# A change to a kernel

A Trainium2 kernel in raw Bass. Each change is traced through the code before it is run; then its result is given, and at the end why.

## The inputs

From the reference program:

~~~python
D_MODEL = 1024
BATCH = 1
SEQ = 512
DEPTH = 1
CTX_LEN = 256
GRID_W = 64
HY_WIDTH = 512
HY_BANDS = 16
HY_EMB = 2 * HY_BANDS + 1
HY_FILTER_ORDER = 64
HY_DECAY_TARGET = 1e-2
HY_DECAY_SHORT = 0.3
HY_DECAY_LONG = 1.5
RW_HEADS = 8
RW_HEAD = 64
RW_WIDTH = RW_HEADS * RW_HEAD
LORA_W = 64
LORA_A = 64
LORA_G = 128
RW_LN_EPS = 64e-5
SCAN_DIRECTIONS = (False, True)
HY_COLS = 3 * HY_WIDTH
RW_COLS = 3 * RW_WIDTH + LORA_W + LORA_A + LORA_G
GATE_COLS = 2 * D_MODEL
IN_COLS = HY_COLS + RW_COLS + GATE_COLS
RW_SPLITS = (RW_WIDTH, 2 * RW_WIDTH, 3 * RW_WIDTH, 3 * RW_WIDTH + LORA_W, 3 * RW_WIDTH + LORA_W + LORA_A)
STATE_LO = RW_WIDTH
STATE_HI = 3 * RW_WIDTH + LORA_W + LORA_A
N_EXPERTS = 16
D_EXPERT = 2048
EC_CAPACITY = 2
NORM_EPS = 1e-6
DEPTH_2 = 2
CHUNK = 64
N_MIXERS = 2
N_HEADS = 16
HEAD_DIM = D_MODEL // N_HEADS
IDX_HEADS = 8
IDX_DIM = 64
TOPK_MAX = 256
Q_BLOCK = 128
ROPE_THETA = 10000.0
SSM_GROUP = 16
N_GROUPS = D_MODEL // SSM_GROUP
SSM_STATE = 64
def setup_inputs(seed=0):
    out = dict(first_inputs(seed))
    for name, value in second_inputs(seed + 1).items():
        if name != "x":
            out[name + "_2"] = value
    return out
def setup_inputs(seed=0):
    import zlib
    import numpy as np
    out = dict(_drawn_inputs(seed))
    spreads = {}
    factors = {'hy_ffn_b1': 3.422,
     'hy_freq': 3.239,
     'rw_ln_b': 3.473,
     'norm_mix_2': 8.0,
     'norm_ffn_2': 6.951,
     'attn_q_gain_2': 8.0,
     'attn_k_gain_2': 8.0,
     'ssm_a_re_2': 64.0,
     'ssm_a_im_2': 39.192,
     'ssm_log_dt_2': 47.376,
     'ssm_b_re_2': 51.28,
     'ssm_b_im_2': 53.08,
     'ssm_c_re_2': 51.896,
     'ssm_c_im_2': 56.672,
     'ffn_conv_b_2': 7.473}
    for name, (base, spread) in spreads.items():
        noise = np.random.default_rng([zlib.crc32(name.encode()), seed]).standard_normal(out[name].shape)
        drawn = base * np.exp(spread * noise) if base else spread * noise
        out[name] = jnp.asarray(drawn.astype(out[name].dtype))
    for name, factor in factors.items():
        out[name] = (out[name] * factor).astype(out[name].dtype)
    return out
~~~

## The kernel

This version passes the check below. Parts that the changes do not touch are left out, as marked.

~~~python
import math
from contextlib import ExitStack, contextmanager
import numpy as np
import concourse.bass as bass
import concourse.mybir as mybir
F32 = mybir.dt.float32
I32 = mybir.dt.int32
ALU = mybir.AluOpType
ACT = mybir.ActivationFunctionType
AX = mybir.AxisListType
P = 128
D = 1024
DT = D // P
L = 512
LT = L // P
# ... lines 16 to 24 left out
N_EXP = 16
# ... lines 26 to 31 left out
HD = 64
IDX_HEADS = 8
# ... lines 34 to 46 left out
def stage(nc, *names):
    sems = [nc.alloc_semaphore(nc_name(nc, n)) for n in names]
    with nc.Block(no_gpsimd_drain=True) as block:
        yield (block, *sems)
    nc.clear_and_free_semaphores(sems)
    nc.all_engine_barrier()
# ... lines 53 to 100 left out
    eye = np.eye(P)
# ... lines 102 to 190 left out
        def sb(name, shape, dt=F32):
            return ctx.enter_context(sbuf(nc, name, shape, dt))
# ... lines 193 to 195 left out
        self.cols = sb("cols", [P, COL_TILES * P])
# ... lines 197 to 199 left out
        self.ps = ctx.enter_context(nc.psum_tensor("banks", [P, 8, 512], F32))
        self.result_stored = nc.alloc_semaphore("result_stored")
        self.ring = WeightRing(nc, ctx, weight_chunks(I))
    def sq(self, name):
        return self.square[:, SQ[name], :]
# ... lines 205 to 212 left out
        def _(sync):
            sync.dma_start(k.square[:], I["k_square"]).then_inc(consts_landed, 16)
            sync.dma_start(k.misc[:], I["k_misc"]).then_inc(consts_landed, 16)
            sync.dma_start(k.x[:], I["x"][0].rearrange("(t p) n -> p t n", p=P)).then_inc(consts_landed, 16)
            k.ring.load_ahead(sync, 0)
            sync.wait_ge(consts_landed, 48)
# ... lines 219 to 234 left out
        def _(pe):
            pe.wait_ge(consts_landed, 48)
            pe.wait_ge(rows_landed, 16 * n_loads[0])
            for t in range(COL_TILES):
                pe.transpose(k.ps[:, t // 4, (t % 4) * P:(t % 4) * P + P], prow[:, t, :], k.sq("eye")).then_inc(turned, 1)
        @block.vector
        def _(dve):
            dve.memset(prow[:], 0.0).then_inc(rows_cleared, 1)
            dve.wait_ge(turned, COL_TILES)
            for t in range(COL_TILES):
                dve.tensor_copy(k.cols[:, t * P:t * P + P], k.ps[:, t // 4, (t % 4) * P:(t % 4) * P + P]).then_inc(columns, 1)
class Modulation:
    def __init__(self, nc, ctx, n, n_buf=4):
        sb = lambda name, shape: ctx.enter_context(sbuf(nc, name, shape, F32))
# ... lines 249 to 255 left out
            def _(sync):
                k.ring.load_ahead(sync, 0)
            @block.vector
            def _(dve):
                dve.memset(self.silu[:], 0.0).then_inc(cleared, 1)
            @block.scalar
            def _(act):
                act.wait_ge(cleared, 1)
                for i, name in enumerate(names):
                    act.activation(self.silu[:, :, i], k.col(name, 0, 8), ACT.Silu).then_inc(silu_done, 1)
    def products(self, pe, k, chunk, bank):
        w = k.ring.chunk(chunk).rearrange("p (k n) -> p k n", k=8)
        for kt in range(DT):
# ... lines 269 to 275 left out
    def finish(self, k, out, bias_name, bias0):
# ... lines 277 to 279 left out
            def _(sync):
                k.ring.load_ahead(sync, 0)
            @block.tensor
            def _(pe):
                for i in range(n):
                    for q in range(4):
                        mm = pe.matmul(k.ps[:, i, 0:48], self.tiles[:, i, q, :], k.sq("eye")[0:48, 0:48], start=q == 0, stop=q == 3)
                mm.then_inc(turned, 1)
            @block.vector
            def _(dve):
                dve.wait_ge(turned, 1)
                for i in range(n):
                    dve.tensor_tensor(out[:, :, i] if n > 1 else out, k.ps[:, i, 0:48], k.col(bias_name, bias0, 48),
                                      ALU.add).then_inc(added, 1)
# ... lines 294 to 300 left out
            def _(sync):
                k.ring.load_ahead(sync, n_chunks)
            @block.tensor
            def _(pe):
                for j in range(n_chunks):
                    k.ring.wait(pe, j)
                    if j >= 4:
                        pe.wait_ge(copied, j - 3)
                    M.products(pe, k, j, j % 4).then_inc(products, 1)
# ... lines 310 to 324 left out
def normed_columns(k, src, nt, scale, shift, out, xn=None, raw=None, col0=0):
    nc = k.nc
    with ExitStack() as ctx:
        sb = lambda name, shape: ctx.enter_context(sbuf(nc, name, shape, F32))
# ... lines 329 to 331 left out
        block, squares, root, rstd, xready, turned, evac_a, evac_v, chained = ctx.enter_context(
            stage(nc, "squares", "root", "rstd", "xready", "turned", "evac_a", "evac_v", "chained"))
        @block.sync
        def _(sync):
            k.ring.load_ahead(sync, 0)
        @block.scalar
        def _(act):
# ... lines 339 to 344 left out
            if out is not None:
                for j in range(1, DT, 2):
                    act.wait_ge(turned, j + 1)
                    act.activation(out[:, j, col0:col0 + nt * P], k.ps[:, j, 0:nt * P], ACT.Identity,
                                   bias=shift[:, j:j + 1], scale=scale[:, j:j + 1]).then_inc(evac_a, 1)
# ... lines 350 to 365 left out
            def _(pe):
                pe.wait_ge(xready, nt)
                for j in range(DT):
                    for t in range(nt):
                        mm = pe.transpose(k.ps[:, j, t * P:t * P + P], xn[:, t, j * P:j * P + P], k.sq("eye"))
                    mm.then_inc(turned, 1)
# ... lines 372 to 377 left out
def project_with_shifts(k, hT, tiles, taps, bias, dst, dst_ctx, ctx_tiles, n_chunks):
    nc = k.nc
    with stage(nc, "products", "middle", "sums", "sums_linked") as (block, products, middle, sums, linked):
        @block.sync
        def _(sync):
            k.ring.load_ahead(sync, n_chunks)
# ... lines 384 to 402 left out
        def _(act):
            for i in range(tiles):
# ... lines 405 to 408 left out
                ins = act.activation(dst(i), k.ps[:, b, :], ACT.Identity, scale=taps[:, tiles + i:tiles + i + 1],
                                     bias=bias[:, i:i + 1] if bias is not None else 0.0)
                if i in ctx_tiles:
                    ins = act.activation(dst_ctx(i), k.ps[:, b + 1, 0:CTX], ACT.Identity,
                                         scale=taps[:, tiles + i:tiles + i + 1],
                                         bias=bias[:, i:i + 1] if bias is not None else 0.0)
                ins.then_inc(middle, 1)
        @block.vector
        def _(dve):
            link = Chain(dve, linked)
            for i in range(tiles):
                b = 2 * (i % 4)
                dve.wait_ge(middle, i + 1)
                before, after = taps[:, i:i + 1], taps[:, 2 * tiles + i:2 * tiles + i + 1]
                shifted_sum(dve, link, dst(i), k.ps[:, b, :], before, after)
                if i in ctx_tiles:
                    shifted_sum(dve, link, dst_ctx(i), k.ps[:, b + 1, 0:CTX], before, after)
                dve.sem_inc(sums, 1)
# ... lines 427 to 431 left out
        def _(sync):
            k.ring.load_ahead(sync, 0)
# ... lines 434 to 457 left out
        sb = lambda name, shape: ctx.enter_context(sbuf(nc, name, shape, F32))
# ... lines 459 to 470 left out
        block, loads, pe_done, act_done, dve_done, linked, z_done = ctx.enter_context(stage(nc, *names))
        LOADS = 16 * 8
        @block.sync
        def _(sync):
            for dst, src in ((feat[:], I["k_feat"]), (w1[:], I["hy_ffn_w1"][0]), (w2[:], I["hy_ffn_w2"][0]),
                             (w3[:], I["hy_ffn_w3"][0])):
                sync.dma_start(dst, src).then_inc(loads, 16)
            for i, name in enumerate(("hy_ffn_b1", "hy_ffn_b2", "hy_freq")):
                sync.dma_start(fcol[:, i:i + 1], I[name][0].rearrange("(p o) -> p o", o=1)).then_inc(loads, 16)
            sync.wait_ge(loads, 16 * 7)
            k.ring.load_ahead(sync, 3)
# ... lines 482 to 611 left out
        def _(sync):
            for d in range(2):
                sync.dma_start(B.lora[0:64, d, :], I["rw_w_up"][0, d]).then_inc(loads, 16)
                sync.dma_start(B.lora[64:128, d, :], I["rw_a_up"][0, d]).then_inc(loads, 16)
            sync.dma_start(B.gup[:], I["rw_g_up"][0]).then_inc(loads, 16)
            sync.wait_ge(loads, 80)
            k.ring.load_ahead(sync, 0)
# ... lines 619 to 665 left out
def rwkv_step(k, B, d, at, latent, M, m0):
# ... lines 667 to 684 left out
    W = B.work
    tile = lambda name: W[name][:, 0:512].rearrange("p (j t) -> p j t", j=4)
    head = lambda name, g, j: W[name][:, (4 * g + j) * P:(4 * g + j + 1) * P]
    group = lambda name, g: W[name][:, 512 * g:512 * g + 512].rearrange("p (j t) -> p j t", j=4)
    bank = lambda b: k.ps[:, b, :].rearrange("p (j t) -> p j t", j=4)
    with stage(nc, "pe_done", "act_done", "dve_done", "pool_done", "spread") as \
            (block, pe_done, act_done, dve_done, pool_done, spread_done):
        @block.sync
        def _(sync):
            k.ring.load_ahead(sync, 2)
            for c in range(2):
                sync.wait_ge(act_done, act_n[("mod", c)])
                for dma in M.spread(sync, m0 % 12 + c, c):
                    dma.then_inc(spread_done, 16)
            sync.wait_ge(spread_done, 128)
# ... lines 700 to 736 left out
                            mm = pe.transpose(k.ps[:, 6 + c, j * P:j * P + P], tile(source)[:, j, :], k.sq("eye"))
# ... lines 738 to 819 left out
        def _(dve):
# ... lines 821 to 852 left out
            for i, (name, _, _) in enumerate(mats):
# ... lines 854 to 856 left out
                for g in range(2):
                    src = bank((2 * i + g) % 6)
                    dve.wait_ge(pe_done, pe_n[(name, g)])
                    if name == "L":
                        ev(("L", g), dve.tensor_tensor(group("L", g), src, bcast(k.sq(strict), 4), ALU.mult))
# ... lines 862 to 874 left out
            for l in range(6):
# ... lines 876 to 879 left out
                for g in range(2):
                    dve.wait_ge(pe_done, pe_n[("X", l, g)])
# ... lines 882 to 901 left out
def rwkv_finish(k, B, out):
# ... lines 903 to 906 left out
    with stage(nc, "pe_done", "act_done", "dve_done") as (block, pe_done, act_done, dve_done):
        @block.sync
        def _(sync):
            k.ring.load_ahead(sync, 0)
        @block.tensor
        def _(pe):
            for j in range(4):
                if j:
                    pe.wait_ge(dve_done, dve_n[("out", j - 1)])
                pe.matmul(k.ps[:, 0, :], k.sq("blocks"), B.y[:, j, :], start=True, stop=True).then_inc(pe_done, 1)
                pe.wait_ge(dve_done, dve_n[("square", j)])
                pe.matmul(k.ps[:, 1, :], k.sq("blocks"), t1[:, 0:512], start=True, stop=True).then_inc(pe_done, 1)
                pe.wait_ge(dve_done, dve_n[("rks", j)])
                pe.matmul(k.ps[:, 2, :], k.sq("blocks"), t2[:, 0:512], start=True, stop=True).then_inc(pe_done, 1)
                pe.matmul(k.ps[:, 3, :], B.gup[:, j * P:j * P + P], B.lg[:], start=True, stop=True).then_inc(pe_done, 1)
        @block.scalar
        def _(act):
            for j in range(4):
                act.wait_ge(dve_done, dve_n[("var", j)])
                act.activation(t3[:, 512:1024], t3[:, 0:512], ACT.Sqrt).then_inc(act_done, 1)
# ... lines 927 to 950 left out
                ev(("add", j), dve.tensor_tensor(y, y, t2[:, 512:1024], ALU.add))
# ... lines 952 to 954 left out
        sb = lambda name, shape: ctx.enter_context(sbuf(nc, name, shape, F32))
# ... lines 956 to 959 left out
        sb = lambda name, shape: ctx.enter_context(sbuf(nc, name, shape, F32))
# ... lines 961 to 965 left out
        sb = lambda name, n: ctx.enter_context(sbuf(nc, "w_" + name, [P, n], F32))
# ... lines 967 to 991 left out
def rw_projection(k, hT, B):
    def dst(i):
# ... lines 994 to 1003 left out
def load_rows(k, dst, src):
    with stage(k.nc, "landed") as (block, landed):
        @block.sync
        def _(sync):
            sync.dma_start(dst, src.rearrange("(t p) n -> p t n", p=P)).then_inc(landed, 16)
            k.ring.load_ahead(sync, 0)
            sync.wait_ge(landed, 16)
# ... lines 1011 to 1015 left out
        def _(sync):
            k.ring.load_ahead(sync, 8)
# ... lines 1018 to 1037 left out
        def _(act):
            for i in range(DT):
                act.wait_ge(products, i + 1)
                if i % 2:
                    act.sem_inc(k.ring.used, 2)
                if i >= 2:
                    act.wait_ge(mixed_done, i - 1)
                b = 4 * (i % 2)
                act.activation(gates[:, i % 2, :, :], k.ps[:, b:b + 2, :], ACT.Sigmoid).then_inc(gated, 1)
        @block.vector
        def _(dve):
            link = Chain(dve, linked)
            for i in range(DT):
                dve.wait_ge(gated, i + 1)
                g, b = gates[:, i % 2, :, :], 4 * (i % 2)
                link(dve.tensor_tensor(g, g, k.ps[:, b + 2:b + 4, :], ALU.mult))
                dve.tensor_tensor(mixed[:, i, :], g[:, 0, :], g[:, 1, :], ALU.add).then_inc(mixed_done, 1)
    k.ring.done(8)
def row_from_columns(k, cols, row):
    nc = k.nc
    with sbuf(nc, "diagonals", [P, DT, P], F32) as diag, stage(nc, "diag_done", "products", "copied") as \
            (block, diag_done, products, copied):
        @block.sync
        def _(sync):
            k.ring.load_ahead(sync, 0)
        @block.vector
        def _(dve):
            for j in range(DT):
                dve.tensor_scalar(diag[:, j, :], k.sq("eye"), cols[:, j:j + 1], None, ALU.mult).then_inc(diag_done, 1)
        @block.tensor
        def _(pe):
            for j in range(DT):
                pe.wait_ge(diag_done, j + 1)
                pe.matmul(k.ps[:, j // 4, (j % 4) * P:(j % 4) * P + P], k.sq("ones"), diag[:, j, :], start=True,
                          stop=True).then_inc(products, 1)
        @block.scalar
        def _(act):
            act.wait_ge(products, DT)
            act.activation(row.rearrange("p (b n) -> p b n", b=2), k.ps[:, 0:2, :], ACT.Copy).then_inc(copied, 1)
def back_to_residual(k, left, right, kts, row, norm):
# ... lines 1078 to 1081 left out
    with sbuf(nc, "update", [P, 2, D], F32) as upd, sbuf(nc, "norm_cols", [P, 4, 4], F32) as ss, \
            stage(nc, "products", "squared", "mean", "rooted", "linked") as (block, products, squared, mean, rooted, linked):
        @block.sync
        def _(sync):
            k.ring.load_ahead(sync, n_chunks)
        @block.tensor
        def _(pe):
            kt = 0
            for c, n_rows in enumerate(kts):
# ... lines 1091 to 1093 left out
                for r in range(n_rows):
                    src = w[:, r, :] if from_ring else right(kt)
# ... lines 1096 to 1107 left out
        def _(act):
            if norm:
                wait_products(act)
                for t in range(LT):
                    if t >= 2:
                        act.wait_ge(squared, t - 1)
                    act.activation(upd[:, t % 2, :], k.ps[:, 2 * t:2 * t + 2, :].rearrange("p b n -> p (b n)"), ACT.Square,
                                   accum_out=ss[:, 0, t:t + 1]).then_inc(squared, 1)
                act.wait_ge(mean, 1)
                act.activation(ss[:, 2, :], ss[:, 1, :], ACT.Sqrt).then_inc(rooted, 1)
        @block.vector
        def _(dve):
            link = Chain(dve, linked)
            wait_products(dve)
            if norm:
                dve.wait_ge(squared, LT)
                dve.tensor_scalar(ss[:, 1, :], ss[:, 0, :], 1.0 / D, EPS, ALU.mult, ALU.add).then_inc(mean, 1)
                dve.wait_ge(rooted, 1)
                link(dve.reciprocal(ss[:, 3, :], ss[:, 2, :]))
            for t in range(LT):
                src = k.ps[:, 2 * t:2 * t + 2, :].rearrange("p b n -> p (b n)")
# ... lines 1129 to 1135 left out
def route(k, h2T, xn, scale, shift, pick, iota, xeT, PT):
    nc, I = k.nc, k.I
    with ExitStack() as ctx:
        sb = lambda name, shape: ctx.enter_context(sbuf(nc, name, shape, F32))
# ... lines 1140 to 1149 left out
        def _(sync):
            sync.dma_start(wr[:], I["router_w"][0].rearrange("(k p) n -> p k n", p=P)).then_inc(loads, 16)
            k.ring.load_ahead(sync, 0)
            sync.wait_ge(loads, 16)
        @block.tensor
        def _(pe):
# ... lines 1156 to 1163 left out
            mm.then_inc(turned, 1)
# ... lines 1165 to 1184 left out
        def _(act):
            for t in range(LT):
                act.wait_ge(maxed, t + 1)
                act.activation(aff[:, t, :], k.ps[:, t, 0:N_EXP], ACT.Exp, bias=sm[:, 0, t:t + 1],
                               accum_out=sm[:, 1, t:t + 1]).then_inc(exps, 1)
            act.wait_ge(turned, 1)
            act.activation(affT[:], k.ps[0:N_EXP, 4, :], ACT.Copy).then_inc(copied, 1)
            for c in range(PAIRS):
# ... lines 1193 to 1195 left out
                act.activation(gate[:, c % 2, :], k.ps[:, 2 * (c % 2) + 1, :], ACT.Copy).then_inc(gate_done, 1)
            for i in range(DT):
                act.wait_ge(gathered, i + 1)
                b = 4 + 2 * (i % 2)
                act.activation(xeT[:, i, :].rearrange("p (b n) -> p b n", b=2), k.ps[:, b:b + 2, :], ACT.Identity,
                               bias=shift[:, i:i + 1], scale=scale[:, i:i + 1]).then_inc(evac, 1)
        @block.vector
        def _(dve):
            link = Chain(dve, linked)
            link(dve.memset(ones[:], 1.0))
            for t in range(LT):
                dve.wait_ge(logits, t + 1)
                dve.tensor_reduce(sm[:, 0, t:t + 1], k.ps[:, t, 0:N_EXP], AX.X, ALU.max, negate=True).then_inc(maxed, 1)
# ... lines 1209 to 1211 left out
            dve.wait_ge(turned, 1)
            dve.wait_ge(copied, 1)
# ... lines 1214 to 1230 left out
def experts(k, xeT, ye):
    nc = k.nc
    with ExitStack() as ctx:
        sb = lambda name, shape: ctx.enter_context(sbuf(nc, name, shape, F32))
        gate, hid, hidT = sb("silu", [P, 2, 512]), sb("hid", [P, 2 * 512]), sb("hid_T", [P, 8, P])
        block, silu_done, hid_done, turned, hidT_done, y_done = ctx.enter_context(
            stage(nc, "silu_done", "hid_done", "turned", "hidT_done", "y_done"))
        taken = k.ring.taken
        first = [12 * e - 4 * (e > 0) for e in range(N_EXP)]
# ... lines 1240 to 1242 left out
        def _(sync):
            k.ring.load_ahead(sync, 12 * N_EXP)
        @block.tensor
        def _(pe):
# ... lines 1247 to 1273 left out
            def turn(e):
# ... lines 1275 to 1277 left out
                for c in range(4):
# ... lines 1279 to 1282 left out
                    if c % 2:
                        mm.then_inc(turned, 1)
# ... lines 1285 to 1296 left out
        def _(act):
            def store(e):
                act.wait_ge(k.ring.used, taken + down_first[e] + 4)
                p0 = 64 * (e % 2)
# ... lines 1301 to 1303 left out
            for e in range(N_EXP):
                act.wait_ge(k.ring.used, taken + first[e] + 4)
# ... lines 1306 to 1312 left out
        def _(dve):
            for e in range(N_EXP):
                dve.wait_ge(silu_done, e + 1)
                dve.wait_ge(k.ring.used, taken + w3_end[e])
                if e:
                    dve.wait_ge(turned, 2 * e)
                dve.tensor_tensor(hid[:].rearrange("p (b n) -> p b n", b=2), gate[:], k.ps[:, 2:4, :], ALU.mult).then_inc(hid_done, 1)
                for i in range(2):
                    dve.wait_ge(turned, 2 * e + i + 1)
# ... lines 1322 to 1360 left out
def load_small(k, pairs):
    with stage(k.nc, "landed") as (block, landed):
        @block.sync
        def _(sync):
            for dst, src in pairs:
                sync.dma_start(dst, src).then_inc(landed, 16)
            k.ring.load_ahead(sync, 0)
            sync.wait_ge(landed, 16 * len(pairs))
def rope_tables(k, pos_i, cos, sin, iota=None):
    nc = k.nc
    with sbuf(nc, "angle", [P, L], F32) as ang, sbuf(nc, "turns", [P, L], F32) as tmp, \
            stage(nc, "angles", "linked", "tables") as (block, angles, linked, tables):
        @block.sync
        def _(sync):
            k.ring.load_ahead(sync, 0)
        @block.vector
        def _(dve):
            link = Chain(dve, linked)
            link(dve.tensor_copy(ang[:], pos_i[:]))
            link(dve.tensor_scalar(ang[:], ang[:], k.misc[:, 0:1], None, ALU.mult))
            wrapped_sine(dve, None, link, ang[:], sin[:], tmp[:])
            quarter_turn(dve, link, sin[:], cos[:], tmp[:])
            dve.sem_inc(angles, 1)
        @block.scalar
        def _(act):
            act.wait_ge(angles, 1)
            act.activation(sin[:], sin[:], ACT.Sin)
            act.activation(cos[:], cos[:], ACT.Sin).then_inc(tables, 1)
# ... lines 1389 to 1393 left out
def attention_projections(k, hT, qT, kT, v, qi, ki, wi):
# ... lines 1395 to 1397 left out
    with stage(nc, "products", "copied") as (block, products, copied):
        @block.sync
        def _(sync):
            k.ring.load_ahead(sync, 8)
        @block.tensor
        def _(pe):
            for n, job in enumerate(jobs):
                b = n % 8
                if n >= 8:
                    pe.wait_ge(copied, n - 7)
# ... lines 1408 to 1435 left out
        def _(act):
            for n, job in enumerate(jobs):
# ... lines 1438 to 1440 left out
                src = k.ps[:, n % 8, :]
                if job[0] == "wi":
                    act.activation(wi[:], src[:, 0:32].rearrange("p (t h) -> p t h", t=4), ACT.Copy, scale=IDX_HEADS ** -0.5).then_inc(copied, 1)
                    continue
                dst = {"q": lambda: qT[:, job[1], :], "k": lambda: kT[:, job[1], :], "qi": lambda: qi[:, job[1], :],
                       "v": lambda: v[:, job[2], 512 * job[1]:512 * job[1] + 512], "ki": lambda: ki[:]}[job[0]]()
                act.activation(dst, src, ACT.Copy).then_inc(copied, 1)
    k.ring.done(8)
def norm_and_rope(k, tiles, cos, sin):
    nc = k.nc
    N = len(tiles)
    with ExitStack() as ctx:
        sb = lambda name, shape: ctx.enter_context(sbuf(nc, name, shape, F32))
        sqr, rms, tmp, eps = sb("squares", [P, 2, L]), sb("rms", [P, 2, L]), sb("rotated", [P, L]), sb("eps", [P, 1])
        block, squared, summed, rooted, ready, rotated, linked, done, eps_set = ctx.enter_context(
            stage(nc, "squared", "summed", "rooted", "ready", "rotated", "linked", "done", "eps_set"))
        @block.sync
        def _(sync):
            k.ring.load_ahead(sync, 0)
        @block.scalar
        def _(act):
            act.wait_ge(eps_set, 1)
            def square(i):
                if i >= 2:
                    act.wait_ge(summed, i - 1)
                act.activation(sqr[:, i % 2, :], tiles[i][0], ACT.Square).then_inc(squared, 1)
            square(0)
            for i in range(N):
                if i + 1 < N:
                    square(i + 1)
                act.wait_ge(summed, i + 1)
                if i >= 2:
                    act.wait_ge(ready, i - 1)
                act.activation(rms[:, i % 2, :], k.ps[:, i % 2, :], ACT.Sqrt, scale=1.0 / HD, bias=eps[:, 0:1]).then_inc(rooted, 1)
        @block.tensor
        def _(pe):
            def total(i):
# ... lines 1478 to 1480 left out
                pe.matmul(k.ps[:, i % 2, :], k.sq("blocks"), sqr[:, i % 2, :], start=True, stop=True).then_inc(summed, 1)
            total(0)
            for i in range(N):
                if i + 1 < N:
# ... lines 1485 to 1488 left out
                pe.matmul(k.ps[:, 2 + i % 2, :], k.sq("rot"), tiles[i][0], start=True, stop=True).then_inc(rotated, 1)
        @block.vector
        def _(dve):
            link = Chain(dve, linked)
            dve.memset(eps[:], EPS).then_inc(eps_set, 1)
            def normalise(i):
                x, gain = tiles[i]
                dve.wait_ge(rooted, i + 1)
                if gain is not None:
                    link(dve.reciprocal(rms[:, i % 2, :], rms[:, i % 2, :]))
# ... lines 1499 to 1501 left out
            for i, (x, _) in enumerate(tiles):
                if i + 1 < N:
# ... lines 1504 to 1509 left out
def index_masks(k, qi, ki, wi, mask):
    nc = k.nc
    units = [(b, h) for b in range(1, LT) for h in range(IDX_HEADS)]
    with ExitStack() as ctx:
        sb = lambda name, shape: ctx.enter_context(sbuf(nc, name, shape, F32))
        relu, score, top8 = sb("relu", [P, 2, L]), sb("score", [P, L]), sb("top8", [P, 8])
        block, logits, rectified, added, linked = ctx.enter_context(stage(nc, "logits", "rectified", "added", "linked"))
        @block.sync
        def _(sync):
            k.ring.load_ahead(sync, 0)
        @block.tensor
        def _(pe):
            for n, (b, h) in enumerate(units):
                if n >= 4:
                    pe.wait_ge(rectified, n - 3)
                p0 = 64 * (h % 2)
                pe.matmul(k.ps[:, n % 4, 0:(b + 1) * P], qi[p0:p0 + 64, h // 2, b * P:b * P + P], ki[p0:p0 + 64, 0:(b + 1) * P],
                          start=True, stop=True).then_inc(logits, 1)
        @block.scalar
        def _(act):
            for n, (b, h) in enumerate(units):
                act.wait_ge(logits, n + 1)
                if n >= 2:
                    act.wait_ge(added, n - 1)
                act.activation(relu[:, n % 2, 0:(b + 1) * P], k.ps[:, n % 4, 0:(b + 1) * P], ACT.Relu, scale=HD ** -0.5).then_inc(rectified, 1)
        @block.vector
        def _(dve):
            link = Chain(dve, linked)
            link(dve.memset(mask[:, 0, :], 0.0))
            link(dve.tensor_scalar(mask[:, 0, 64:P], mask[:, 0, 64:P], k.misc[:, 5:6], None, ALU.add))
            for n, (b, h) in enumerate(units):
                w = (b + 1) * P
                dve.wait_ge(rectified, n + 1)
                src = relu[:, n % 2, 0:w]
                if h == 0:
                    link(dve.tensor_scalar(score[:, 0:w], src, wi[:, b, h:h + 1], None, ALU.mult))
                else:
                    link(dve.scalar_tensor_tensor(out=score[:, 0:w], in0=src, scalar=wi[:, b, h:h + 1], in1=score[:, 0:w],
                                                  op0=ALU.mult, op1=ALU.add))
                dve.sem_inc(added, 1)
                if h == IDX_HEADS - 1:
                    link(dve.tensor_scalar(score[:, w - 64:w], score[:, w - 64:w], k.misc[:, 5:6], None, ALU.add))
                    for _ in range(TOPK // 8):
                        link(dve.max(top8[:], score[:, 0:w]))
# ... lines 1554 to 1569 stand in the diff
        @block.tensor
# ... lines 1571 to 1669 stand in the diff
                                 sb1("ki", [P, L]))
            wi, mask, gains = sb1("wi", [P, LT, IDX_HEADS]), sb1("mask", [P, LT, L]), sb1("gains", [P, 2])
            cos, sin, pos_i = sb1("cos", [P, L]), sb1("sin", [P, L]), sb1("positions", [P, L], I32)
            col = lambda name: I[name][0].rearrange("(p o) -> p o", o=1)
            load_small(k, [(pos_i[:], I["positions_2"].to_broadcast([P, L])), (gains[0:64, 0:1], col("attn_q_gain_2")),
                           (gains[64:128, 0:1], col("attn_q_gain_2")), (gains[0:64, 1:2], col("attn_k_gain_2")),
                           (gains[64:128, 1:2], col("attn_k_gain_2"))])
            rope_tables(k, pos_i, cos, sin)
            attention_projections(k, hT, qT, kT, v, qi, ki, wi)
            tiles = [(qi[:, i, :], None) for i in range(4)] + [(ki[:], None)]
# ... lines 1680 to 1688 stand in the diff
    with sbuf(nc, "ffn_act", [P, FF_T, L], F32) as out:
        with sbuf(nc, "conv", [P, 2, 2, L], F32) as conv, sbuf(nc, "silu", [P, 2, L], F32) as silu, \
                stage(nc, "products", "middle", "conved", "gated", "linked", "out_done") as \
                (block, products, middle, conved, gated, linked, out_done):
            tap = lambda i, c, s: k.col("ffn_conv_w_2", 132 * layer + 44 * s + 22 * c + i)
            @block.sync
            def _(sync):
                k.ring.load_ahead(sync, 11)
            @block.tensor
            def _(pe):
                for i in range(FF_T):
                    j, m, b = i // 2, i % 2, 2 * (i % 4)
                    if m == 0:
                        k.ring.wait(pe, j)
                    w = k.ring.chunk(j).rearrange("p (c k n) -> p c k n", c=2, k=8)
                    if i >= 4:
                        pe.wait_ge(conved, i - 3)
                    for c in range(2):
                        for kt in range(8):
                            mm = pe.matmul(k.ps[:, b + c, :], w[:, c, kt, m * P:m * P + P], hT[:, kt, :], start=kt == 0, stop=kt == 7)
                    mm.then_inc(products, 1)
            @block.scalar
            def _(act):
# ... lines 1712 to 1716 left out
                for i in range(FF_T):
# ... lines 1718 to 1723 left out
                    for c in range(2):
                        ins = act.activation(conv[:, i % 2, c, :], k.ps[:, b + c, :], ACT.Identity, scale=tap(i, c, 2),
                                             bias=k.col("ffn_conv_b_2", 44 * layer + 22 * c + i))
# ... lines 1727 to 1752 left out
def second_layers(k, which=(0, 1)):
    nc = k.nc
    for i in which:
        mod = k.mod2[:, i, :]
        with sbuf(nc, "scales", [P, 16], F32) as sc, sbuf(nc, "gain_row", [P, D], F32) as row, \
                sbuf(nc, "h_T", [P, DT, L], F32) as hT:
            with stage(nc, "scaled") as (block, scaled):
                @block.vector
                def _(dve):
                    for c, name in ((0, "norm_mix_2"), (1, "norm_ffn_2")):
                        dve.scalar_tensor_tensor(out=sc[:, 8 * c:8 * c + 8], in0=mod[:, 24 * c + 8:24 * c + 16], scalar=1.0,
                                                 in1=k.col(name, 8 * i, 8), op0=ALU.add, op1=ALU.mult).then_inc(scaled, 1)
# ... lines 1765 to 1775 left out
ST = D // SSM_C * SSM_P // P
def s5_factors(k, fac, BT, CT):
    nc, I = k.nc, k.I
    with ExitStack() as ctx:
        sb = lambda name, shape: ctx.enter_context(sbuf(nc, name, shape, F32))
# ... lines 1781 to 1784 left out
        cols = sb("coefs", [P, 6, ST])
        bre, bim, t3, bb = sb("b_re", [P, ST, SSM_C]), sb("b_im", [P, ST, SSM_C]), sb("b_tmp", [P, ST, SSM_C]), sb("bb", [P, 2, ST, SSM_C])
        craw, cx = sb("c_raw", [P, 2, DT, SSM_P]), sb("c_by_parity", [P, 2, DT, P])
        bx = sb("b_wide", [P, 2, 2, 4, P])
        block, loads, waved, waves, linked, small_done, turned, cols_done, cx_done, ct_turned, ct_done, bx_done, bt_turned, bt_done = \
            ctx.enter_context(stage(nc, "loads", "waved", "waves", "linked", "small_done", "turned", "cols_done", "cx_done",
                                    "ct_turned", "ct_done", "bx_done", "bt_turned", "bt_done"))
        @block.sync
        def _(sync):
            for i, name in enumerate(("ssm_a_re_2", "ssm_a_im_2")):
                sync.dma_start(raw[:, i, :].rearrange("t (g p) -> t g p", g=2), I[name][0].rearrange("(t g) p -> t g p", g=2)).then_inc(loads, 16)
            sync.dma_start(ldt[:], I["ssm_log_dt_2"][0].rearrange("(t g) -> t g", g=2)).then_inc(loads, 16)
            for dst, name in ((bre, "ssm_b_re_2"), (bim, "ssm_b_im_2")):
                for g in range(2):
                    sync.dma_start(dst[64 * g:64 * g + 64, :, :], I[name][0].rearrange("(t g) p c -> g p t c", g=2)[g]).then_inc(loads, 16)
            for i, name in enumerate(("ssm_c_re_2", "ssm_c_im_2")):
                sync.dma_start(craw[:, i, :, :], I[name][0].rearrange("(i g) c p -> (g c) i p", g=8)).then_inc(loads, 16)
            k.ring.load_ahead(sync, 0)
            sync.wait_ge(loads, 16 * 9)
        @block.scalar
        def _(act):
            act.wait_ge(loads, 16 * 9)
            act.activation(ldt[:], ldt[:], ACT.Exp).then_inc(waves, 1)
            act.wait_ge(waved, 1)
            act.activation(S["decay"][:], S["decay"][:], ACT.Exp).then_inc(waves, 1)
            act.activation(S["sin"][:], S["sin"][:], ACT.Sin)
            act.activation(S["cos"][:], S["cos"][:], ACT.Sin).then_inc(waves, 1)
            for c in range(2):
                act.wait_ge(ct_turned, c + 1)
                act.activation(CT[:, c, :, :].rearrange("p (b i) n -> p b (i n)", b=2), k.ps[:, 2 * c:2 * c + 2, :], ACT.Copy,
                               scale=1.0 - 2 * c).then_inc(ct_done, 1)
            for i in range(DT):
                act.wait_ge(bt_turned, i + 1)
                b = 4 + 2 * (i % 2)
                act.activation(BT[:, :, 4 * i:4 * i + 4, :], k.ps[:, b:b + 2, :].rearrange("p c (s n) -> p c s n", s=4),
                               ACT.Copy).then_inc(bt_done, 1)
        @block.vector
        def _(dve):
# ... lines 1823 to 1840 left out
            link(dve.reciprocal(S["den"][:], S["den"][:]))
# ... lines 1842 to 1854 left out
            dve.wait_ge(turned, 1)
            link(dve.tensor_copy(cols[:].rearrange("p c t -> p (c t)"), k.ps[:, 7, 0:6 * ST]))
            link(dve.tensor_copy(fac[:], cols[:, 0:4, :]))
# ... lines 1858 to 1861 left out
            cre, cim = spread(cols[:, 4, :], SSM_C), spread(cols[:, 5, :], SSM_C)
# ... lines 1863 to 1869 left out
            for i in range(DT):
                if i >= 2:
                    dve.wait_ge(bt_turned, i - 1)
                for s in range(4):
                    for g in range(2):
                        c0 = 32 * s + 16 * g
# ... lines 1876 to 1880 left out
        def _(pe):
# ... lines 1882 to 1884 left out
            mm.then_inc(turned, 1)
# ... lines 1886 to 1900 left out
def s5_scan(k, u, fac, BT, CT, trow):
    nc = k.nc
    with ExitStack() as ctx:
        sb = lambda name, shape: ctx.enter_context(sbuf(nc, name, shape, F32))
# ... lines 1905 to 1914 left out
        def _(sync):
            k.ring.load_ahead(sync, 0)
        @block.scalar
        def _(act):
            act.wait_ge(magic_set, 2)
            def round_turns(s):
                if s >= 2:
                    act.wait_ge(phased, s - 1)
                act.activation(whole[:, s % 2, :], trow[:], ACT.Identity, scale=fac[:, 3, s:s + 1], bias=magic[:, 0:1]).then_inc(near_done, 1)
                act.wait_ge(near_done, s + 1)
                act.activation(whole[:, s % 2, :], whole[:, s % 2, :], ACT.Identity, bias=magic[:, 1:2]).then_inc(rounded, 1)
            def gelu(i):
                act.wait_ge(summed, i + 1)
                act.activation(u[:, i, :], ysum[:, i % 2, :], ACT.Gelu_apprx_tanh).then_inc(gelued, 1)
            round_turns(0)
            for s in range(ST):
# ... lines 1931 to 1938 left out
                act.activation(wv[:, 1, :], f[:, s % 2, :], ACT.Sin, scale=PI_DOWN).then_inc(half_done, 1)
                act.wait_ge(half_done, s + 1)
                act.activation(wv[:, 1, :], wv[:, 1, :], ACT.Square, scale=math.sqrt(2.0)).then_inc(waves, 1)
# ... lines 1942 to 1962 left out
        def _(pe):
# ... lines 1964 to 1971 left out
            for s in range(ST):
# ... lines 1973 to 1976 left out
                if q == 0 and i >= 2:
                    pe.wait_ge(summed, i - 1)
# ... lines 1979 to 1983 left out
        def _(dve):
# ... lines 1985 to 2009 left out
            def output(i):
                dve.wait_ge(products, 4 * i + 4)
                if i >= 2:
                    dve.wait_ge(gelued, i - 1)
                dve.scalar_tensor_tensor(out=ysum[:, i % 2, :], in0=u[:, i, :], scalar=k.col("ssm_d_2", i), in1=k.ps[:, 4 + i % 2, :],
                                         op0=ALU.mult, op1=ALU.add).then_inc(summed, 1)
# ... lines 2016 to 2044 left out
        def _(sync):
            k.ring.load_ahead(sync, 4)
# ... lines 2047 to 2072 left out
        def _(dve):
            link = Chain(dve, linked)
            for m in range(2 * LT):
                n, t = m // LT, m % LT
                s = sg[:, m % 2, :]
                xs = k.x[:, t, 512 * n:512 * n + 512]
                dve.wait_ge(gated, m + 1)
                link(dve.tensor_tensor(s, s, k.ps[:, t, :], ALU.mult))
                link(dve.tensor_tensor(s, s, row[:, 512 * n:512 * n + 512], ALU.mult))
                link(dve.tensor_tensor(xs, xs, s, ALU.add))
                dve.sem_inc(updated, 1)
# ... lines 2084 to 2103 left out
        def _(sync):
            sync.dma_start(out.rearrange("(t p) n -> p t n", p=P), k.x[:]).then_inc(k.result_stored, 16)
            sync.wait_ge(k.result_stored, 16)
# ... lines 2107 to 2127 left out
~~~

## The check

Each version is built for the chip and then run in the instruction-level simulator with its race detector on. The run must end, and the outputs must be finite and agree with the reference within bounds. A version can fail by a data race, a semaphore race, a deadlock, NaN or inf, wrong values, a read of memory that it has not written, or a refusal by the build. The simulator fills memory that was never written with NaN and refuses most reads of bytes that still belong to an earlier tile.

## Change 1, to the kernel above

~~~diff
--- before.py
+++ after.py
@@ -1554,16 +1554,18 @@
                         link(dve.match_replace(score[:, 0:w], top8[:], score[:, 0:w], 2 * NEG))
                     link(dve.tensor_scalar(mask[:, b, 0:w], score[:, 0:w], 1.5 * NEG, 1.0, ALU.is_lt, ALU.subtract))
                     link(dve.tensor_scalar(mask[:, b, 0:w], mask[:, b, 0:w], -NEG, None, ALU.mult))
-def attend(k, qT, kT, v, mask, o):
+def attend(k, qT, kT, v, mask, oT):
     nc = k.nc
     units = [(b, h) for b in range(LT) for h in range(HEADS)]
     N = len(units)
+    DEPTH = 3
+    BIG = 3.0e38
     with ExitStack() as ctx:
         sb = lambda name, shape: ctx.enter_context(sbuf(nc, name, shape, F32))
-        s, p, pT, cols = sb("scores", [P, 2, L]), sb("probs", [P, 2, L]), sb("probs_T", [P, 2, L]), sb("cols", [P, 3, 4])
-        score_bank = (0, 1, 6, 7)
-        block, scored, maxed, expd, turned, copied, summed, masked, inverted, o_done = ctx.enter_context(
-            stage(nc, "scored", "maxed", "expd", "turned", "copied", "summed", "masked", "inverted", "o_done"))
+        s, p, pT = sb("scores", [P, DEPTH, L]), sb("probs", [P, DEPTH, L]), sb("probs_T", [P, DEPTH, L])
+        cols = sb("cols", [P, 3, DEPTH])
+        block, scored, maxed, expd, inverted, weighted, turned, copied, summed, o_done = ctx.enter_context(
+            stage(nc, "scored", "maxed", "expd", "inverted", "weighted", "turned", "copied", "summed", "o_done"))
         @block.sync
         def _(sync):
             k.ring.load_ahead(sync, 0)
@@ -1571,99 +1573,95 @@
         def _(pe):
             def score(n):
                 b, h = units[n]
-                if n >= 4:
-                    pe.wait_ge(masked, n - 3)
+                if n >= DEPTH:
+                    pe.wait_ge(maxed, n - DEPTH + 1)
                 p0, w = 64 * (h % 2), (b + 1) * P
-                pe.matmul(k.ps[:, score_bank[n % 4], 0:w], qT[p0:p0 + 64, h // 2, b * P:b * P + P], kT[p0:p0 + 64, h // 2, 0:w],
+                pe.matmul(k.ps[:, n % DEPTH, 0:w], qT[p0:p0 + 64, h // 2, b * P:b * P + P], kT[p0:p0 + 64, h // 2, 0:w],
                           start=True, stop=True).then_inc(scored, 1)
+            def turn(n):
+                b, h = units[n]
+                pe.wait_ge(weighted, n + 1)
+                if n >= DEPTH:
+                    pe.wait_ge(copied, n - DEPTH + 1)
+                for kt in range(b + 1):
+                    mm = pe.transpose(k.ps[:, 3 + n % DEPTH, kt * P:kt * P + P], p[:, n % DEPTH, kt * P:kt * P + P], k.sq("eye"))
+                mm.then_inc(turned, 1)
             def output(n):
                 b, h = units[n]
                 pe.wait_ge(copied, n + 1)
+                group = n // 8
+                if n % 8 == 0 and group >= 2:
+                    pe.wait_ge(o_done, group - 1)
+                p0, c0 = 64 * (h % 2), (h % 8) // 2 * P
+                for kt in range(b + 1):
+                    mm = pe.matmul(k.ps[p0:p0 + 64, 6 + group % 2, c0:c0 + P], v[:, kt, h * HD:(h + 1) * HD],
+                                   pT[:, n % DEPTH, kt * P:kt * P + P], start=kt == 0, stop=kt == b)
+                mm.then_inc(summed, 1)
+            for n in range(DEPTH):
+                score(n)
+            for n in range(N + 2):
+                if n < N:
+                    turn(n)
+                if 0 < n and n + 2 < N:
+                    score(n + 2)
                 if n >= 2:
-                    pe.wait_ge(o_done, n - 1)
-                for kt in range(b + 1):
-                    mm = pe.matmul(k.ps[:, 4 + n % 2, 0:HD], pT[:, n % 2, kt * P:kt * P + P], v[:, kt, h * HD:(h + 1) * HD],
-                                   start=kt == 0, stop=kt == b)
-                mm.then_inc(summed, 1)
-            score(0)
-            score(1)
-            for n in range(N):
-                if n + 2 < N:
-                    score(n + 2)
-                b, h = units[n]
-                pe.wait_ge(expd, n + 1)
-                if n >= 2:
-                    pe.wait_ge(copied, n - 1)
-                for kt in range(b + 1):
-                    mm = pe.transpose(k.ps[:, 2 + n % 2, kt * P:kt * P + P], p[:, n % 2, kt * P:kt * P + P], k.sq("eye"))
-                mm.then_inc(turned, 1)
-                if n:
-                    output(n - 1)
-            output(N - 1)
+                    output(n - 2)
         @block.scalar
         def _(act):
             def copy(n):
                 b, h = units[n]
                 act.wait_ge(turned, n + 1)
+                if n >= DEPTH:
+                    act.wait_ge(summed, n - DEPTH + 1)
+                act.activation(pT[:, n % DEPTH, 0:(b + 1) * P], k.ps[:, 3 + n % DEPTH, 0:(b + 1) * P], ACT.Copy).then_inc(copied, 1)
+            for n in range(N + 2):
+                if n < N:
+                    b, h = units[n]
+                    w = (b + 1) * P
+                    act.wait_ge(maxed, n + 1)
+                    if n >= DEPTH:
+                        act.wait_ge(turned, n - DEPTH + 1)
+                    act.activation(p[:, n % DEPTH, 0:w], s[:, n % DEPTH, 0:w], ACT.Exp, scale=-1.0,
+                                   bias=cols[:, 0, n % DEPTH:n % DEPTH + 1],
+                                   accum_out=cols[:, 1, n % DEPTH:n % DEPTH + 1]).then_inc(expd, 1)
                 if n >= 2:
-                    act.wait_ge(summed, n - 1)
-                act.activation(pT[:, n % 2, 0:(b + 1) * P], k.ps[:, 2 + n % 2, 0:(b + 1) * P], ACT.Copy).then_inc(copied, 1)
-            for n, (b, h) in enumerate(units):
-                act.wait_ge(maxed, n + 1)
-                if n >= 2:
-                    act.wait_ge(turned, n - 1)
-                if n >= 4:
-                    act.wait_ge(inverted, n - 3)
-                act.activation(p[:, n % 2, 0:(b + 1) * P], s[:, n % 2, 0:(b + 1) * P], ACT.Exp, bias=cols[:, 0, n % 4:n % 4 + 1],
-                               accum_out=cols[:, 1, n % 4:n % 4 + 1]).then_inc(expd, 1)
-                if n:
-                    copy(n - 1)
-            copy(N - 1)
+                    copy(n - 2)
         @block.vector
         def _(dve):
-            def finish(n):
+            def masked(n):
                 b, h = units[n]
+                i, w = n % DEPTH, (b + 1) * P
+                dve.wait_ge(scored, n + 1)
+                if n >= DEPTH:
+                    dve.wait_ge(expd, n - DEPTH + 1)
+                dve.tensor_tensor_reduce(out=s[:, i, 0:w], in0=k.ps[:, i, 0:w], in1=mask[:, b, 0:w], scale=-HD ** -0.5, scalar=BIG,
+                                         op0=ALU.add, op1=ALU.min, accum_out=cols[:, 0, i:i + 1]).then_inc(maxed, 1)
+            def weigh(n):
+                b, h = units[n]
+                i, w = n % DEPTH, (b + 1) * P
                 dve.wait_ge(expd, n + 1)
-                dve.reciprocal(cols[:, 2, n % 4:n % 4 + 1], cols[:, 1, n % 4:n % 4 + 1]).then_inc(inverted, 1)
-                dve.wait_ge(summed, n + 1)
+                dve.reciprocal(cols[:, 2, i:i + 1], cols[:, 1, i:i + 1]).then_inc(inverted, 1)
                 dve.wait_ge(inverted, n + 1)
-                dve.tensor_scalar(o[:, b, h * HD:(h + 1) * HD], k.ps[:, 4 + n % 2, 0:HD], cols[:, 2, n % 4:n % 4 + 1], None,
-                                  ALU.mult).then_inc(o_done, 1)
-            for n, (b, h) in enumerate(units):
-                w = (b + 1) * P
-                dve.wait_ge(scored, n + 1)
-                if n >= 2:
-                    dve.wait_ge(expd, n - 1)
-                dve.scalar_tensor_tensor(out=s[:, n % 2, 0:w], in0=k.ps[:, score_bank[n % 4], 0:w], scalar=HD ** -0.5, in1=mask[:, b, 0:w],
-                                         op0=ALU.mult, op1=ALU.add).then_inc(masked, 1)
-                dve.wait_ge(masked, n + 1)
-                dve.tensor_reduce(cols[:, 0, n % 4:n % 4 + 1], s[:, n % 2, 0:w], AX.X, ALU.max, negate=True).then_inc(maxed, 1)
-                if n >= 2:
-                    finish(n - 2)
-            finish(N - 2)
-            finish(N - 1)
-def turn_tokens(k, src, dst):
-    nc = k.nc
-    with stage(nc, "turned", "copied") as (block, turned, copied):
-        @block.sync
-        def _(sync):
-            k.ring.load_ahead(sync, 0)
-        @block.tensor
-        def _(pe):
-            for j in range(DT):
-                for t in range(LT):
-                    mm = pe.transpose(k.ps[:, j, t * P:t * P + P], src[:, t, j * P:j * P + P], k.sq("eye"))
-                mm.then_inc(turned, 1)
-        @block.scalar
-        def _(act):
-            for j in range(DT):
-                act.wait_ge(turned, j + 1)
-                act.activation(dst[:, j, :], k.ps[:, j, :], ACT.Copy).then_inc(copied, 1)
+                dve.tensor_scalar(p[:, i, 0:w], p[:, i, 0:w], cols[:, 2, i:i + 1], None, ALU.mult).then_inc(weighted, 1)
+            def keep(group):
+                b, first = group // 2, 4 * (group % 2)
+                dve.wait_ge(summed, 8 * group + 8)
+                dve.tensor_copy(oT[:, first:first + 4, b * P:b * P + P],
+                                k.ps[:, 6 + group % 2, :].rearrange("p (j n) -> p j n", j=4)).then_inc(o_done, 1)
+            masked(0)
+            masked(1)
+            for n in range(N):
+                if n + 2 < N:
+                    masked(n + 2)
+                weigh(n)
+                if n % 8 == 3 and n >= 11:
+                    keep((n - 11) // 8)
+            keep(N // 8 - 1)
 def sparse_attention(k, hT, row):
     nc, I = k.nc, k.I
     with ExitStack() as ctx:
         sb = lambda name, shape, dt=F32: ctx.enter_context(sbuf(nc, name, shape, dt))
-        o = sb("attention_out", [P, LT, D])
+        oT = sb("attention_out_T", [P, DT, L])
         with ExitStack() as c1:
             sb1 = lambda name, shape, dt=F32: c1.enter_context(sbuf(nc, name, shape, dt))
             qT, kT, v, qi, ki = (sb1("q_T", [P, 8, L]), sb1("k_T", [P, 8, L]), sb1("v_tok", [P, LT, D]), sb1("qi", [P, 4, L]),
@@ -1680,9 +1678,7 @@
             tiles += [(qT[:, i, :], gains[:, 0:1]) for i in range(8)] + [(kT[:, i, :], gains[:, 1:2]) for i in range(8)]
             norm_and_rope(k, tiles, cos, sin)
             index_masks(k, qi, ki, wi, mask)
-            attend(k, qT, kT, v, mask, o)
-        oT = sb("attention_out_T", [P, DT, L])
-        turn_tokens(k, o, oT)
+            attend(k, qT, kT, v, mask, oT)
         back_to_residual(k, lambda kt: oT[:, kt, :], None, [4, 4], row, False)
 def conv_ffn(k, hT, layer, row):
     nc = k.nc
~~~

### Trace

1. Inventory, in diff order.
- Signature: `attend` takes `oT` instead of `o`; `DEPTH = 3` and `BIG = 3.0e38` are added.
- Buffers: scores, probs and probs_T go from 2 to 3 slots of L; cols becomes [P, 3, 3]. `score_bank` goes; semaphore `masked` goes and `weighted` comes.
- PE: score uses banks 0 to 2, the new `turn` uses banks 3 to 5, and output writes transposed results into banks 6 and 7. The issue loop is reordered.
- ACT: Exp gets `scale=-1.0`; copy lags by two units.
- DVE: `tensor_tensor_reduce` replaces two instructions, `weigh` scales p in place, and `keep` copies 8 heads at a time to oT.
- `turn_tokens` is removed, `o` is replaced by `oT`, and the call passes `oT`.

2. Arithmetic of `masked`. With scale applied to the sum, s = -(qk + mask)/8, and the accumulator holds min(s), which is -max of the logits. Exp computes exp(-s + min s) = exp(logit - max), as softmax needs. The mask is now divided by 8. NEG's value is left out, so the margin cannot be computed, but a large negative value survives this. The operands are one PSUM input and one SBUF input, with fp32 results in SBUF. The Trainium skill allows at most one tensor input from PSUM on VectorE, so that limit is kept.

3. Layout of output. The stationary operand is `v[:, kt, h * HD:(h + 1) * HD]`, [keys, 64]. The moving operand is pT, [keys, 128 queries]. The result is [64, 128] at p0 = 64*(h%2), column (h%8)//2*128. Take n = 27: b = 1, h = 11, group 3, bank 7, p0 = 64, c0 = 128. `keep(3)` computes b = 1 and first = 4, so the column block goes to oT tile 5 = 11//2, partitions 64 to 127. That is feature 11*64 = 704 = 5*128 + 64. The layout agrees with `oT[:, kt, :]` in the residual step.

4. Does a later head's `start` spoil an earlier head in the same bank? Each group of kt ends before the next begins. The Trainium skill's PSUM page says that the first matmul clears bits, not data. Completed sums therefore stay, and `keep` reads them intact.

5. Slot reuse, middle trip n = 20.
- score(20) waits maxed >= 18, so masked(17) has left bank 2.
- masked(20) waits expd >= 18, so exp(17) has read s slot 2 and cols row 0.
- exp(20) waits turned >= 18. turn(17) itself waited weighted >= 18, so both p slot 2 and the reciprocal's read of cols row 1 are finished.
- turn(20) waits copied >= 18.
- copy(20) waits summed >= 18.

Each reuse has its wait.

6. Same-engine chain in `weigh`: the reciprocal increments inverted, and `dve.wait_ge(inverted, n + 1)` stands before the scale reads cols row 2. The next write of that slot, three units on, follows expd, which follows turned and weighted. It is ordered.

7. Banks 6 and 7: output(16) opens group 2 and waits o_done >= 1, which is keep(0). `keep(0)` waits summed >= 8 and copies bank 6 while PE is in bank 7. The two do not meet in one bank.

8. Issue order in the prologue, by hand. PE queue: score(0), score(1), score(2); then n=0: turn(0), with score skipped because `0 < n` is false; n=1: turn(1), score(3); n=2: turn(2), score(4), output(0).
DVE queue: masked(0), masked(1); n=0: masked(2), weigh(0); n=1: masked(3), weigh(1); n=2: masked(4), weigh(2).
ACT queue: exp(0), exp(1), exp(2) and copy(0), exp(3) and copy(1).

9. Run those queues with values.
- PE issues three scores: scored reaches 3.
- DVE runs masked(0), masked(1), masked(2): maxed reaches 3.
- ACT runs exp(0) and exp(1): expd is 2. exp(2) waits maxed >= 3 only, since n < 3, so it runs too: expd is 3.
- DVE runs weigh(0), which waits expd >= 1: weighted is 1.
- PE turn(0) waits weighted >= 1 and passes: turned is 1.
- ACT copy(0) waits turned >= 1: copied is 1.

10. Next trip. PE's next item is turn(1), with `pe.wait_ge(weighted, n + 1)`, that is weighted >= 2. weighted is 1, and only weigh(1) raises it. On DVE, weigh(1) stands behind `masked(n + 2)` with n = 1, that is masked(3). Its first line is `dve.wait_ge(scored, n + 1)`, that is scored >= 4. scored is 3, and only score(3) raises it. On PE, score(3) stands behind turn(1).

11. Is there a way out of that ring? Could the prologue have issued score(3)? `for n in range(DEPTH)` with DEPTH = 3 gives 0, 1, 2 only. Could `0 < n` have let score(n+2) run at n=0? That would be score(2), already issued. Could PE pass turn(1)? Its wait stands ahead of score(3) in the one PE stream, and the skill's partial reordering covers only LDWEIGHTS pulled ahead, with matmuls in program order. N is 64, so both `n + 2 < N` tests hold. ACT goes on to exp(3), which waits maxed >= 4 and stops as well. The ring is closed whatever the timing.

12. Remaining places. At the tail (N = 64), the loop's last keep is at n = 59, keep(6), and keep(7) follows the loop, so all 8 groups are kept. The score, prob and prob_T buffers grow by 6 KiB per partition, oT takes the 16 KiB that o held, and the rest of the total is in lines left out. Nothing printed shows a refusal. The removed `turn_tokens` held its own waits, its use of the `k.ps` banks and a `k.ring.load_ahead(sync, 0)` that `attend` has too.

13. Weighing. Data paths, slots and banks all close. The fault is in issue order: PE waits in turn(1) for weigh(1), and DVE waits in masked(3) for score(3), which PE has queued after turn(1). It is certain on every schedule and comes before any output is stored. The forecast is a deadlock at the second unit. The residual risk is a build refusal of the new reduce instruction or of space.

Verdict before the run: it deadlocks (chance of passing: 3 in 100).

### Result

The version deadlocked.

~~~text
DeadlockException: Deadlock detected!
simulate(): machine quiescent with 21 timeline(s) still parked — deadlock:
  Core 0: DVE waits for PE, PE waits for DVE.
  Core 0: DVE is stuck at I-15072 (EventSemaphore, just before kernel.py:1637): scored_350 (Sem105) is 3 and must be >= 4. PE I-14047 (Matmult, kernel.py:1579) would add 1, but comes 1 instruction after I-14045, where PE is stuck; 60 more instructions would add to it.
  Core 0: PE is stuck at I-14045 (Matmult, kernel.py:1587): weighted_354 (Sem109) is 1 and must be >= 2. DVE I-15077 (TensorScalarPtr, kernel.py:1645) would add 1, but comes 4 instructions after I-15072, where DVE is stuck; 62 more instructions would add to it.
  Core 0: SP is stuck at I-15537 (EventSemaphore): barrier_Pool_Activation_PE_DVE_SP_release (Sem97) is 0 and must be >= 1. PL I-15539 (EventSemaphore, just before kernel.py:51) would add 4, but comes 1 instruction after I-15538, where PL is stuck; 34 more instructions would add to it.
  Co
~~~

## Trying a fix

Step 10 found this ring: DVE at line 1637 has scored at 3 of 4, PE at line 1587 has weighted at 1 of 2. The cut message adds nothing against it. The repair must issue `score(n + 2)` ahead of `turn(n)`; the DVE order can stay.

~~~diff
--- before.py
+++ after.py
@@ -1601,8 +1601,8 @@
                 score(n)
             for n in range(N + 2):
+                if 0 < n and n + 2 < N:
+                    score(n + 2)
                 if n < N:
                     turn(n)
-                if 0 < n and n + 2 < N:
-                    score(n + 2)
                 if n >= 2:
                     output(n - 2)
~~~

`score(n + 2)` now waits only for `masked(n - 1)` and follows `turn(n - 1)`, whose `weigh(n - 1)` DVE issues before `masked(n + 2)`; the ring opens on every trip. Banks and counts are unchanged, and trip 61 still issues the last score, 63. `keep` needs only outputs two trips behind. The remaining risk is what the deadlock hid: the values from `tensor_tensor_reduce`, whose scaling of the sum no complete run has shown yet. Chance of passing: 88 in 100.

The patched version passed the check.

The pass confirms that the order on PE was the whole fault for the check and bears out the values from `tensor_tensor_reduce`; the patched version was not run on a chip. The patch cures the ring and gives up no part of the change: `weigh(n)` already follows `masked(n + 2)`, which needs that score. The try's "must" holds only while the DVE order stays: by the printed waits, moving `weigh(n)` ahead of `masked(n + 2)` on DVE would open the ring too (not run). In the forecast, `keep` needing "only outputs two trips behind" holds inside the loop; `keep(N // 8 - 1)` follows it.

## Why change 1 failed

The deciding rule comes from the code: `turn(n)` needs `weigh(n)`, `weigh(n)` follows `masked(n + 2)`, and that needs `score(n + 2)`, so this score must stand before `turn(n)` on PE. Before the change it did, and the transposes waited only for `expd` and, from n = 2 on, for `copied`. A chip would be harmed too: the Trainium skill's page on debugging hangs gives an unsatisfiable set of semaphore waits as a cause (not run).

The trace in hindsight. The forecast of the trace was right. Steps 10 and 11 decided it, on the queues written out in step 8, and they hold. The message's remaining increments (1 plus 60, and 1 plus 62) bring both counts to 64, the N used. Step 2 took the order of scale and add in the reduce instruction without a page, and left NEG's margin open. Step 12 left the space total open. The patched version keeps both that instruction and those buffers, and it passed, which settles these doubts for the check.

To carry over. When a software pipeline's issue order or its waits change, write the first trips of each engine's queue side by side. For every wait, check that the increment it needs does not stand behind a wait in another queue that depends on the first, here score(n + 2) against turn(n).
